# A change to a kernel

A Trainium2 kernel in raw Bass. Each change is traced through the code before it is run; then its result is given, and at the end why.

## The inputs

From the reference program:

~~~python
D_MODEL = 2048
BATCH = 1
SEQ = 256
DEPTH = 1
ATTN_HEAD_DIM = 64
D_ATTN = D_MODEL // 2
N_ATTN_HEADS = D_ATTN // ATTN_HEAD_DIM
ROT_DIM = ATTN_HEAD_DIM // 4
ROPE_THETA = 500000.0
DILATED_PATTERNS = ((128, 1), (512, 4), (2048, 16))
ATTN_BLOCK = 128
SSM_HEAD_DIM = 64
D_SSM = D_MODEL // 2
N_SSM_HEADS = D_SSM // SSM_HEAD_DIM
SSM_GROUPS = 4
SSM_STATE = 128
CONV_WIDTH = 4
SSD_CHUNK = 128
D_CONV = D_SSM + 2 * SSM_GROUPS * SSM_STATE
DT_MIN = 1e-3
DT_MAX = 1e-1
D_MIX = D_ATTN + D_SSM
D_IN = 3 * D_ATTN + D_SSM + D_CONV + N_SSM_HEADS
N_MEM = 256
N_CROSS_HEADS = 4
CROSS_HEAD_DIM = 128
D_CROSS = N_CROSS_HEADS * CROSS_HEAD_DIM
D_FF = 4 * D_MODEL
EPS = 1e-6
D_RNN = D_MODEL
RNN_BLOCKS = 16
RNN_BLOCK = D_RNN // RNN_BLOCKS
RNN_CONV = 4
LRU_C = 8.0
HEAD_DIM = 128
N_HEADS = D_MODEL // HEAD_DIM
N_KV_HEADS = 4
GROUP = N_HEADS // N_KV_HEADS
IDX_HEADS = 16
IDX_DIM = 64
TOPK_MAX = 256
Q_BLOCK = 128
ROPE_FRAC = 4
FFN_CONV = 3
LN_EPS = 1e-5
D_IN_2 = sum(SPLITS)
def setup_inputs(seed=0):
    out = dict(first_inputs(seed))
    for name, value in second_inputs(seed + 1).items():
        if name != "x":
            out[name + "_2"] = value
    return out
def setup_inputs(seed=0):
    import zlib
    import numpy as np
    out = dict(_drawn_inputs(seed))
    spreads = {}
    factors = {'g_cross': 6.183, 'g_mem': 4.419, 'g_cq': 4.916, 'g_ck': 6.498}
    for name, (base, spread) in spreads.items():
        noise = np.random.default_rng([zlib.crc32(name.encode()), seed]).standard_normal(out[name].shape)
        drawn = base * np.exp(spread * noise) if base else spread * noise
        out[name] = jnp.asarray(drawn.astype(out[name].dtype))
    for name, factor in factors.items():
        out[name] = (out[name] * factor).astype(out[name].dtype)
    return out
~~~

## The kernel

This version passes the check below. Parts that the changes do not touch are left out, as marked.

~~~python
from contextlib import ExitStack
import numpy as np
import concourse.bass as bass
from concourse import mybir
F32 = mybir.dt.float32
F32R = mybir.dt.float32r
I32 = mybir.dt.int32
ALU = mybir.AluOpType
ACT = mybir.ActivationFunctionType
AX_X = mybir.AxisListType.X
RAW = 5
RING = 4
# ... lines 13 to 60 left out
ROUNDS = [(0, 4), (4, 4), (8, 3)]
# ... lines 62 to 69 left out
    for job, c in (("z", 0), ("z", 1), ("q", 0), ("k", 0), ("v", 0), ("q", 1), ("k", 1), ("v", 1)):
# ... lines 71 to 75 left out
    for job in ("w_ck", "w_cq", "w_cv"):
# ... lines 77 to 89 left out
    for job, n in (("q2", 4), ("xr", 4), ("gr", 4), ("rnn", 4), ("att", 4), ("w_out2", 4)):
# ... lines 91 to 108 left out
class Bufs:
    def __init__(self, n, slots, wait):
        self.n, self.wait, self.load, self.booked, self.of, self.over = n, wait, [0] * slots, [], {}, {}
    def span(self, take, give):
        return range(take, max(give + self.wait, take + 1))
    def book(self, key, take, give, step, count):
        for t in self.span(take, give):
            self.load[t] += 1
            assert self.load[t] <= self.n, key
        self.booked.append((take, give, key, step, count))
    def settle(self):
        until, by = [0] * self.n, [None] * self.n
        for take, give, key, step, count in sorted(self.booked, key=lambda b: b[0]):
# ... lines 122 to 125 left out
class Plan:
    def __init__(self):
        self.grans = granules()
        self.at, self.slot, self.first, self.last = {}, [], {}, {}
        t = 0
        for g, (job, c, k, n) in enumerate(self.grans):
# ... lines 132 to 149 left out
        self.T, self.P, self.B = Bufs(NT, self.slots, 1), Bufs(NP, self.slots, 1), Bufs(NB, self.slots, 0)
    def end(self, job, c=0):
        return self.slot[self.last[job, c]]
    def count(self, job, c=0):
        return self.last[job, c] + 1
    def put(self, step, unit, slot):
        assert self.latest.get(step, 0) <= slot < self.slots, (step, unit, slot)
        self.latest[step] = slot
        self.count_of[step] = self.nth[step, unit] = self.count_of.get(step, 0) + 1
        self.due.setdefault(step, {}).setdefault(slot, []).append(unit)
# ... lines 160 to 182 left out
def norm_steps(P, n, sq):
    acc, add = None, 0
    for u, t in enumerate(sq):
# ... lines 186 to 192 left out
        else:
            was, add = add, max(t, add) + 1
            P.put(f"norm_add{n}", u, add)
            P.T.book(("norm", n, u), t, add, f"norm_add{n}", u)
            for s in range(was + 1, add + 1):
                P.T.load[s] += 1
    P.put(f"norm_add{n}", len(sq), add + 1)
    steps = ("norm_sum", "norm_rs") if n in (2, 3) else ("norm_sum", "norm_rs", "norm_spread", "norm_row")
    end = P.chain(add + 2, n, steps, (P.B, ("norm", n), "norm_sum", steps[-1]))
    for s in range(acc, add + 1):
        P.T.load[s] -= 1
    P.T.book(("norm", n, 0), acc, [t for t, x in P.due["norm_sum"].items() if n in x][0], "norm_sum", n + 1)
# ... lines 205 to 207 left out
def head_steps(P, u, t):
# ... lines 209 to 213 left out
    for H in heads(u):
        bufs += [(P.P, ("sm", H), "sm_max", "sm_tr"), (P.T, ("sm", H), "sm_copy", "sm_av"),
                 (P.B, ("sm_qk", H), "sm_qk", "sm_exp" if cross else "sm_max"),
                 (P.B, ("sm_tr", H), "sm_tr", "sm_copy"),
                 (P.B, ("sm_av", H), "sm_av", "co_l" if cross else "sm_out")]
    return P.chain(t, u, steps, *bufs, apart=("sm_tr",) if 4 <= u < 8 else ())
def ln_steps(P, l, job, c0, add, u0):
    e = [P.end(job, c0 + c) for c in range(4)]
# ... lines 222 to 234 stand in the diff
            P.T.book(("ln_sq", l, u), sq[u], acc, "ln_acc", 6 * l + u)
            if u == 1:
# ... lines 237 to 242 stand in the diff
    P.T.book(("ln_sq", l, 0), sq[0], s1, "ln_s1", l + 1)
    for u in (6, 7):
        P.T.book(("ln_sq", l, u), sq[u], late, "ln_s2", l + 1)
    for i, step in enumerate(("ln_s2", "ln_stat", "ln_rows")):
        P.put(step, l, late + i)
    P.B.book(("ln_s", l), s1, late + 10, *(("ln_y", 10) if l else ("ln_yw", 6)))
    P.B.book(("ln_mean2", l), late + 2, late + 5, "ln_meanrow", l + 1)
    for u in range(8):
# ... lines 251 to 257 left out
        if l == 0 and pool:
            P.T.book(("ln_y", l, u), take, t, "ln_hi", 2 * u + 2)
        else:
            end = t + 1 if l else t + 5
            P.put("ln_fin", (l, u), end)
            P.T.book(("ln_y", l, u), take, end, "ln_fin", P.count_of["ln_fin"])
def make_plan():
    P = Plan()
    E, T, B = P.end, P.T, P.B
# ... lines 267 to 270 left out
    for u in range(8):
        P.put("norm_sq0", u, 1 + u // 2)
        add = 7 + u // 3
        if u:
            P.put("norm_add0", u, add)
            T.book(("norm", 0, u), 1 + u // 2, add, "norm_add0", u)
    P.put("norm_add0", 8, add)
    rs = P.chain(add + 1, 0, ("norm_sum", "norm_rs", "norm_spread", "norm_row"), (B, ("norm", 0), "norm_sum", "norm_row"))
    T.book(("norm", 0, 0), 1, [t for t, x in P.due["norm_sum"].items() if 0 in x][0], "norm_sum", 1)
# ... lines 280 to 316 left out
    out, sq = [], []
# ... lines 318 to 326 left out
    sq = []
# ... lines 328 to 346 left out
    sq = []
# ... lines 348 to 408 left out
        P.chain(max([s for s, x in P.due["at_mul"].items() if u in x][0], P.slot[P.first["att", 3] + u]) + 1, u,
                ("mg_hi", "mg_lo"))
    ln_steps(P, 0, "w_out2", 0, "add2", 0)
# ... lines 412 to 424 left out
class Signals:
    def __init__(self, nc, ctx, plan):
        self.nc, self.ctx, self.plan, self.sems = nc, ctx, plan, {}
    def __getitem__(self, step):
        while step in SHARED:
            step = SHARED[step]
        if step not in self.sems:
            self.sems[step] = self.ctx.enter_context(self.nc.semaphore("s_" + step))
# ... lines 433 to 442 left out
    def wait_ge(self, sem, value):
        if self.seen.get(sem.name, 0) < value:
            self.seen[sem.name] = value
            self.e.wait_ge(sem, value)
# ... lines 447 to 463 left out
def program(nc, A):
    CL, CN = cst_layout()
    VL, VN = col_layout()
    P = make_plan()
    ctx = ExitStack()
    with ctx:
# ... lines 470 to 477 left out
        xg = sb("xg", [128, 16 + 4096])
        xT = xg[:, 16:].rearrange("p (f t) -> p f t", f=16)
        x_in = A["xg"][:, 16:].rearrange("p (f t) -> p f t", f=16)
# ... lines 481 to 541 left out
        def pair(x, u):
            return flat(x[:, 2 * u:2 * u + 2, :])
        def bank(job, c, b):
            return ps[2 * (P.chunks.index((job, c)) % 2) + b]
        def T(*key):
            return Ts[P.T.of[key]]
        def S(*key):
            return ps[4 + P.B.of[key]]
        def Pt(*key):
            return Ps[P.P.of[key]]
        def free_T(on, *key):
            if P.T.over[key]:
                on.wait_ge(*s(*P.T.over[key]))
# ... lines 555 to 557 left out
        def free_S(on, *key):
            if P.B.over[key]:
                on.wait_ge(*s(*P.B.over[key]))
        def root(i):
            return small[:, 16 * i:16 * i + 16]
        def weights(g):
# ... lines 564 to 569 left out
            name, chunk, first = {
# ... lines 571 to 577 left out
            if job == "w_down":
                c, first = c % 4, 8 * (c // 4)
            if job == "w_down2":
                c, first = c % 4, 2 * ROUNDS[c // 4][0]
            return A[name][chunk + c, first + k].rearrange("p k n -> p (k n)"), GRAN
        def slot(x, g):
# ... lines 584 to 616 left out
        sums = ("w_out_s", "w_out_a", "w_co", "w_down", "w_out2", "w_down2")
        def qk_of(j):
            c, t = j // 4, j % 2
            return (qT, kT)[j // 2 % 2][:, 4 * c:4 * c + 4, 128 * t:128 * t + 128], bank("qk"[j // 2 % 2], c, t), t
# ... lines 621 to 639 left out
            return (0, a), (a, a + 256)
        def sync(e):
            on = Waits(e)
            def load(g):
# ... lines 644 to 652 stand in the diff
            for f in range(4, 16, 2):
                e.dma_start(xT[:, f:f + 2, :], x_in[:, f:f + 2, :]).then_inc(s[f"x{f // 2}"], 16)
                if f // 2 < RAW:
                    load(f // 2)
            def lru_load(n):
                if n >= 4:
                    on.wait_ge(*s("lru_pe", n - 3))
                e.dma_start(lw[:, n % 4, :, :], A["lru"][n]).then_inc(s[f"lw{n % 4}"], 16)
            for t in range(P.slots):
# ... lines 662 to 667 left out
                if t == 3:
                    e.dma_start(cst[:, :], A["cst"]).then_inc(s["cst"], 16)
                    e.dma_start(cols[:, :], A["cols"]).then_inc(s["cols"], 16)
                    e.dma_start(cosA[:, 0:2].bitcast(I32), A["pos"]).then_inc(s["pos"], 16)
                if t == P.slot[P.first["v", 1]]:
                    on.wait_ge(*s("ssm_gain", 4))
                    for f in range(0, 16, 4):
                        e.dma_start(memT[:, f:f + 4, :], A["memT"][:, f:f + 4, :]).then_inc(s["mem"], 16)
                if t == P.slot[P.first["w_up", 0]]:
                    on.wait_ge(*s("mem_lo", 8))
                    on.wait_ge(*s("norm_sq2", 8))
                    e.dma_start(tab[:, :, :], A["tab"]).then_inc(s["tab"], 16)
# ... lines 680 to 685 left out
                for l, u in P("ln_fin", t):
                    if l == 1:
                        on.wait_ge(*s("ln_fin", P.nth["ln_fin", (l, u)]))
                        e.dma_start(A["out"][:, 2 * u:2 * u + 2, :], xT[:, 2 * u:2 * u + 2, :]).then_inc(s["out"], 16)
            on.wait_ge(s["out"], 128)
        def tensor(e):
# ... lines 692 to 699 left out
            def token_sums(out, c, src, n, start):
                for i in range(n):
                    for k in range(2):
                        m = mm(out[:, c + k:c + k + 1], src[:, i * 256 + k * 128:i * 256 + k * 128 + 128],
                               C("ones")[:, 0:1], start=(start and i == 0 and k == 0))
                return m
            def pair_over(job, c):
# ... lines 707 to 716 left out
                elif job == "w_out_s":
                    on.wait_ge(*s("adds", 2 * c + 2))
# ... lines 719 to 740 left out
                elif job == "gr":
                    on.wait_ge(*s("gr_gelu", 2 * c + 2))
                elif job == "rnn":
                    on.wait_ge(*s("rn_tanh", 2 * c + 2))
# ... lines 745 to 751 stand in the diff
                    on.wait_ge(*s("mu_taps", 2 * c + 2))
                else:
                    on.wait_ge(*s("add3", 2 * c + 2))
            def operand(job, c, k):
# ... lines 756 to 773 left out
                elif job == "w_out2" and c == 0:
# ... lines 775 to 777 left out
            def first_gran():
                out = (bank("xbc", 0, 0), bank("xbc", 0, 1))
                for i in range(2):
                    on.wait_ge(*s("x_lo", i + 1))
                    for h in range(2):
                        on.wait_ge(*part_done("lo", i, h))
                        for j in (2 * h, 2 * h + 1):
                            to = out[h][:, (j % 2) * 256:(j % 2) * 256 + 256]
                            for p, (w, o) in enumerate(((WH, XH), (WH, XL), (WL, XH))):
                                m = mm(to, tiles(slot(w, 0))[j][:, i, :], o[:, i, :], i == 0 and j % 2 == 0 and p == 0)
                m.then_inc(s["gemm"], 1)
            def gran(g):
                job, c, k, n = P.grans[g]
                q = P.chunks.index((job, c))
                if k == 0 and q >= 2:
                    pair_over(*P.chunks[q - 2])
                operand(job, c, k)
# ... lines 795 to 800 stand in the diff
                if job == "w_down2":
                    oh, ol = AH4, AL4
                if job == "w_out_s":
                    oh, ol = MH, ML
                passes = ((h, oh), (h, ol), (l, oh))
                out = (bank(job, c, 0), bank(job, c, 1))
# ... lines 807 to 816 left out
                elif job in ("q", "k", "v", "w_ck", "w_cq", "w_cv", "v2"):
                    for t in range(2):
                        to = out[t][:, :]
                        for i in range(2):
                            kt = (2 * k + i + 8) % 16 if job == "w_cq" else 2 * k + i
                            for p, (w, o) in enumerate(passes):
                                m = mm(to, o[:, kt, t * 128:t * 128 + 128], w[:, 512 * i:512 * i + 512],
                                       k == 0 and i == 0 and p == 0)
                elif g in halved or g + 1 in halved:
                    last = g in halved
                    if not last:
# ... lines 828 to 838 stand in the diff
                        m.then_inc(s["ln_half"], 1)
                    return
                elif g == 1 or job == "w_gate2" and c == 0:
                    for i in range(2):
# ... lines 843 to 847 left out
                        for j in range(4):
                            to = out[j // 2][:, (j % 2) * 256:(j % 2) * 256 + 256]
                            for p, (w, o) in enumerate(passes):
                                m = mm(to, tiles(w)[j][:, i, :], o[:, 2 * k + i, :],
                                       k == 0 and j % 2 == 0 and i == 0 and p == 0)
# ... lines 853 to 862 stand in the diff
                free_S(on, "norm", n)
                token_sums(S("norm", n), 0, T("norm", n, 0), 1, True).then_inc(s["norm_sum"], 1)
            def norm_spread(n):
                on.wait_ge(*s("norm_rs", n + 1))
# ... lines 867 to 869 left out
            def dt_rows(_):
                on.wait_ge(*s("dt_copy", 1))
                free_S(on, "dt_rows")
# ... lines 873 to 875 left out
            def dt_sums(_):
                out, dta = S("dt_sums"), dts[:, 4, :]
                on.wait_ge(*s("dt_end", 1))
                free_S(on, "dt_sums")
# ... lines 880 to 882 left out
            def xs_pe(g):
                out = S("xs", g)
                on.wait_ge(*s("xbc_silu", g + 1))
                free_S(on, "xs", g)
# ... lines 887 to 891 left out
            def cb_pe(g):
                out = S("cb", g)
                on.wait_ge(*s("xbc_silu", 7 + g // 2))
                free_S(on, "cb", g)
# ... lines 896 to 917 left out
            def ssm_sum(g):
                on.wait_ge(*s("ssm_sq", g + 1))
                free_S(on, "ssm", g)
                token_sums(S("ssm", g), 0, T("ssm", g), 2, True).then_inc(s["ssm_sum"], 1)
# ... lines 922 to 983 left out
            def kw_pe(_):
                kw, out, to = T("kw"), S("kw_dup"), S("kw_tr")
# ... lines 986 to 988 left out
                free_S(on, "kw_tr")
                for t in range(2):
                    m = tr(to[:, 80 * t:80 * t + 80], kw[0:80, t * 128:t * 128 + 128], 80)
                m.then_inc(s["kw_pe"], 1)
            def ix_qk(u):
# ... lines 994 to 996 left out
                for h in two_heads:
                    free_S(on, "ix", h)
# ... lines 999 to 1004 left out
            def lru_pe(u):
                for n in (2 * u, 2 * u + 1):
# ... lines 1007 to 1009 left out
                    free_S(on, "lru", n)
                    mm(out[:, 0:256], lw[:, n % 4, 0, :], xr[:, n, :])
                    mm(out[:, 256:512], lw[:, n % 4, 1, :], xr[:, n, :]).then_inc(s["lru_pe"], 1)
            def ln_mean(l):
                on.wait_ge(*(s("add2", 2) if l == 0 else s("add3", 18)))
                free_S(on, "ln_mean", l)
                token_sums(S("ln_mean", l), 0, flat(xT[:, 0:4, :]), 4, True).then_inc(s["ln_mean"], 1)
# ... lines 1017 to 1021 left out
            def ln_s1(l):
                out = S("ln_s", l)
                on.wait_ge(*s("ln_acc", 6 * l + 6))
                free_S(on, "ln_s", l)
                token_sums(out, 0, T("ln_x", l), 1, True)
# ... lines 1027 to 1039 stand in the diff
                    mm(out[:, 0:256], C("ones"), cst[:, a:a + 256])
            def ln_rows(l):
                on.wait_ge(*s("ln_stat", l + 1))
                for n, c in enumerate((8, 9, 10, 11)):
                    m = spread(S("ln_s", l)[:, 128 * n:128 * n + 128], stat[:, c:c + 1])
                m.then_inc(s["ln_rows"], 1)
                free_S(on, "ln_mean2", l)
# ... lines 1047 to 1106 left out
        def scalar(e):
            on = Waits(e)
            own = Tick(s["act"])
            def fn(out, x, func, **kw):
                return e.activation(out, x, func, **kw)
            def high(g):
                on.wait_ge(s[f"raw{g % RAW}"], 16 * (g // RAW + 1))
                if g >= RING:
                    on.wait_ge(s["gemm"], g - RING + 1)
# ... lines 1116 to 1118 left out
            def first_hi():
                for i in range(2):
                    on.wait_ge(s["x0" if i else "x0_first"], 16)
                    gain_high(XH, i, xT, "g_mix", i).then_inc(s["x_hi"], 1)
# ... lines 1123 to 1126 left out
            def second_hi():
                on.wait_ge(s["x1"], 16)
                for i in range(2):
                    gain_high(XH, 2 + i, xT, "g_mix", 2 + i).then_inc(s["x_hi"], 1)
                    on.wait_ge(s["raw1" if i else "raw1_first"], 16)
                    fn(second_half(slot(WH, 1), i), second_raw(i), ACT.Copy).then_inc(second_done("hi", i)[0], 1)
            def x_hi(f):
                on.wait_ge(s[f"x{f // 2}"], 16)
                for n in (f, f + 1):
                    gain_high(XH, n, xT, "g_mix", n).then_inc(s["x_hi"], 1)
            def norm_sq(n, u):
                x = (xT, qT, memT, xT, xT)[n]
                free_T(on, "norm", n, u)
                if n == 0:
                    if u == 0:
                        on.wait_ge(s["x0_first"], 16)
# ... lines 1143 to 1151 left out
                fn(T("norm", n, u)[:, :], pair(x, u), ACT.Square).then_inc(s[f"norm_sq{n}"], 1)
# ... lines 1153 to 1164 left out
            def xbc_tanh(u):
                on.wait_ge(*s("xbc_taps", u + 1))
                fn(T("xbc", u)[:, :], pair(xbc, u), ACT.Tanh).then_inc(s["xbc_tanh"], 1)
            def dt_copy(_):
                free_T(on, "dt")
                on.wait_ge(s["gemm"], P.count("dt"))
                fn(T("dt")[0:16, 0:256], bank("dt", 0, 0)[0:16, 0:256], ACT.Copy).then_inc(s["dt_copy"], 1)
# ... lines 1172 to 1178 left out
            def z_tanh(u):
                free_T(on, "z", u)
                on.wait_ge(*s("z_scale", u + 1))
                fn(T("z", u)[:, :], pair(zT, u), ACT.Tanh, scale=0.5).then_inc(s["z_tanh"], 1)
# ... lines 1183 to 1196 left out
            def ssm_sq(g):
                free_T(on, "ssm", g)
                on.wait_ge(*s("ssd_out", 2 * g + 2))
                fn(T("ssm", g)[:, :], pair(zT, g), ACT.Square).then_inc(s["ssm_sq"], 1)
# ... lines 1201 to 1209 left out
            def qk_sq(j):
                _, x, _ = qk_of(j)
                free_T(on, "qk", j)
                on.wait_ge(s["gemm"], P.count("qk"[j // 2 % 2], j // 4))
                fn(T("qk", j)[:, :], x[:, :], ACT.Square).then_inc(s["qk_sq"], 1)
# ... lines 1215 to 1219 left out
            def v_copy(u):
                c, t = u // 2, u % 2
                on.wait_ge(s["gemm"], P.count("v", c))
# ... lines 1223 to 1242 left out
            def sm_out(u):
                on.wait_ge(*s("sm_av", u + 1))
                if 8 <= u < 12:
                    on.wait_ge(s["gemm"], P.count("w_cv"))
# ... lines 1247 to 1249 left out
            def ma_hi(u):
                on.wait_ge(s["gemm"], P.count("v", 1))
# ... lines 1252 to 1254 left out
            def ca_hi(u):
                on.wait_ge(s["gemm"], P.count("v", 1) if u < 4 else P.count("w_out_a", 3))
                on.wait_ge(*s("adda", u + 1))
                gain_high(XH, (2 * u + 8) % 16, xT, "g_cross", 2 * u)
                gain_high(XH, (2 * u + 9) % 16, xT, "g_cross", 2 * u + 1).then_inc(s["ca_hi"], 1)
            def mem_hi(u):
                on.wait_ge(*s("ma_lo", 4))
                on.wait_ge(s["gemm"], P.count("w_out_s", 3))
                gain_high(AH2, 2 * u, memT, "g_mem", 2 * u)
                gain_high(AH2, 2 * u + 1, memT, "g_mem", 2 * u + 1).then_inc(s["mem_hi"], 1)
            def hn_sq(u):
                job = ("w_ck", "w_cq")[u]
                on.wait_ge(s["gemm"], P.count(job))
# ... lines 1268 to 1278 left out
            def cv_copy(t):
                on.wait_ge(*s("norm_rs", 3))
                on.wait_ge(s["gemm"], P.count("w_cv"))
                fn(cv[:, t, :], bank("w_cv", 0, t)[:, :], ACT.Copy, scale=rcol[:, 4 + t:5 + t]).then_inc(s["cv_copy"], 1)
            def ml_hi(u):
                on.wait_ge(*s("addc", u + 1))
                gain_high(XH, 2 * u, xT, "g_mlp", 2 * u)
                gain_high(XH, 2 * u + 1, xT, "g_mlp", 2 * u + 1).then_inc(s["ml_hi"], 1)
            def up_relu(u):
                free_T(on, "up", u)
                on.wait_ge(s["gemm"], P.count("w_up", u // 2))
                fn(T("up", u)[:, :], bank("w_up", u // 2, u % 2)[:, :], ACT.Relu).then_inc(s["up_relu"], 1)
            def up_hi(u):
                f = 2 * (u % 8)
                on.wait_ge(s["gemm"], P.count("w_co", 3) if u < 8 else P.count("w_down", 4 * (u // 8) - 1))
                on.wait_ge(*s("up_sq", u + 1))
                fn(AH2[:, f:f + 2, :], two(T("up", u)), ACT.Copy).then_inc(s["up_hi"], 1)
            def x3_hi(u):
                on.wait_ge(s["gemm"], P.count("w_up", 15))
                on.wait_ge(*s("dn", 25 + u))
                fn(XH[:, 2 * u:2 * u + 2, :], xT[:, 2 * u:2 * u + 2, :], ACT.Copy).then_inc(s["x3_hi"], 1)
# ... lines 1300 to 1305 left out
            def qi_copy(u):
                on.wait_ge(s["gemm"], P.count("qi", u // 2))
                fn(pair(qi, u), bank("qi", u // 2, u % 2)[:, :], ACT.Copy).then_inc(s["qi_copy"], 1)
            def kw_copy(_):
                free_T(on, "kw")
                on.wait_ge(s["gemm"], P.count("kiwi"))
                fn(T("kw")[0:80, 0:256], bank("kiwi", 0, 0)[0:80, 0:256], ACT.Copy).then_inc(s["kw_copy"], 1)
# ... lines 1313 to 1322 left out
            def v2_copy(t):
                on.wait_ge(s["gemm"], P.count("v2"))
                fn(v2[:, t, :], bank("v2", 0, t)[:, :], ACT.Copy).then_inc(s["v2_copy"], 1)
            def xr_tap(u):
                b = bank("xr", u // 2, u % 2)
                on.wait_ge(s["gemm"], P.count("xr", u // 2))
# ... lines 1329 to 1357 left out
            def gr_sq(u):
                free_T(on, "gr", u)
                on.wait_ge(s["gemm"], P.count("gr", u // 2))
                fn(T("gr", u)[:, :], bank("gr", u // 2, u % 2)[:, :], ACT.Square).then_inc(s["gr_sq"], 1)
            def gr_tanh(u):
                b = T("gr", u)
                on.wait_ge(*s("gr_poly", u + 1))
                fn(b[:, :], b[:, :], ACT.Tanh, scale=float(np.sqrt(2.0 / np.pi))).then_inc(s["gr_tanh"], 1)
            def rn_tanh(u):
                free_T(on, "rn", u)
                on.wait_ge(s["gemm"], P.count("rnn", u // 2))
                fn(T("rn", u)[:, :], bank("rnn", u // 2, u % 2)[:, :], ACT.Tanh, scale=0.5).then_inc(s["rn_tanh"], 1)
            def at_tanh(u):
                free_T(on, "at", u)
                on.wait_ge(s["gemm"], P.count("att", u // 2))
                fn(T("at", u)[:, :], bank("att", u // 2, u % 2)[:, :], ACT.Tanh, scale=0.5).then_inc(s["at_tanh"], 1)
            def mg_hi(u):
                on.wait_ge(s["gemm"], P.first["att", 3] + u + 1)
                on.wait_ge(*s("at_mul", u + 1))
                fn(XH[:, 2 * u:2 * u + 2, :], xr[:, 2 * u:2 * u + 2, :], ACT.Copy, scale=0.5).then_inc(s["mg_hi"], 1)
            def ln_shiftrow(l):
# ... lines 1379 to 1387 stand in the diff
                fn(rb[:, 3, :], S("ln_mean2", l)[:, 0:256], ACT.Copy).then_inc(s["ln_meanrow"], 1)
            def weighed(l, u):
                y = T("ln_y", l, u)
                on.wait_ge(*s("ln_sub", P.nth["ln_yw", (l, u)]))
                for n in range(2):
                    f = 2 * u + n
                    m = fn(xT[:, f, :], y[:, 256 * n:256 * n + 256], ACT.Identity, scale=V(("ln1_g", "ln2_g")[l], f),
                           bias=V(("ln1_b", "ln2_b")[l], f))
                return m
            def ln_hi(u):
                y = T("ln_y", 0, u)
                on.wait_ge(s["gemm"], P.count("w_out2", 3))
                if u == 0:
                    ln_meanrow(0)
                if u in ON_POOL[0]:
                    weighed(0, u).then_inc(*own.up())
                    on.wait_ge(*own.now)
                    fn(XH[:, 2 * u:2 * u + 2, :], xT[:, 2 * u:2 * u + 2, :], ACT.Copy).then_inc(s["ln_hi"], 2)
# ... lines 1406 to 1410 left out
            def ln_fin(l, u):
# ... lines 1412 to 1419 left out
                for n in range(2):
                    f = 2 * u + n
                    on.wait_ge(*s("ln_y", 2 * P.nth["ln_y", (l, u)] + n - 1))
                    m = fn(xT[:, f, :], y[:, 256 * n:256 * n + 256], ACT.Identity, bias=V(("ln1_b", "ln2_b")[l], f))
                m.then_inc(s["ln_fin"], 1)
            def gt_tap(u):
                x, y = bank("w_gate2", u // 2, u % 2), T("gt", u)
                free_T(on, "gt", u)
                on.wait_ge(s["gemm"], P.count("w_gate2", u // 2))
# ... lines 1429 to 1433 left out
            def gt_tanh(u):
                free_T(on, "gt_tanh", u)
                on.wait_ge(*s("gt_taps", u + 1))
                fn(T("gt_tanh", u)[:, :], T("gt", u)[:, :], ACT.Tanh).then_inc(s["gt_tanh"], 1)
            def mu_tap(u):
                x, y = bank("w_lin2", u // 2, u % 2), T("mu", u)
                free_T(on, "mu", u)
                on.wait_ge(s["gemm"], P.count("w_lin2", u // 2))
# ... lines 1442 to 1446 left out
            def mu_hi(u):
                r = u // 8
                f = 2 * (u - 2 * ROUNDS[r][0])
                if r:
# ... lines 1451 to 1460 stand in the diff
                x_hi(f)
                high(f // 2)
            for t in range(P.slots):
                for u in P("ln_hi", t):
# ... lines 1465 to 1471 left out
                for l, u in P("ln_sq", t):
                    ln_sq(l, u)
# ... lines 1474 to 1574 left out
        def gpsimd(e):
# ... lines 1576 to 1588 left out
            def ln_acc(l, u):
                x, q = T("ln_x", l), T("ln_sq", l, 0)
                if u > 1:
                    on.wait_ge(*s("ln_acc", 6 * l + u - 1))
                if u == 6:
# ... lines 1594 to 1600 stand in the diff
                add(q[:, :], q[:, :], T("ln_sq", l, u)[:, :]).then_inc(s["ln_acc"], 1)
            def ln_sub(l, u):
                y = two(T("ln_y", l, u))
                on.wait_ge(*s("ln_meanrow", l + 1))
# ... lines 1605 to 1615 left out
        def vector(e):
            on = Waits(e)
            own = Tick(s["dve"])
            def tt(out, a, b, op):
                return e.tensor_tensor(out, a, b, op)
# ... lines 1621 to 1629 left out
            def gain_low(oh, ol, to, src, gain, f):
                return stt(ol[:, to, :], src[:, f, :], V(gain, f), f32(oh[:, to, :]), ALU.mult, ALU.subtract)
            def pair_low(oh, ol, f, src):
                return tt(ol[:, f:f + 2, :], src, f32(oh[:, f:f + 2, :]), ALU.subtract)
            def first_lo():
                for i in range(2):
                    on.wait_ge(s["x_hi"], i + 1)
                    gain_low(XH, XL, i, xT, "g_mix", i).then_inc(s["x_lo"], 1)
# ... lines 1638 to 1641 left out
            def second_lo():
                for i in range(2):
                    on.wait_ge(s["x_hi"], i + 3)
                    gain_low(XH, XL, 2 + i, xT, "g_mix", 2 + i).then_inc(s["x_lo"], 1)
# ... lines 1646 to 1648 left out
            def x_lo(f):
                for n in (f, f + 1):
                    on.wait_ge(s["x_hi"], n + 1)
                    gain_low(XH, XL, n, xT, "g_mix", n).then_inc(s["x_lo"], 1)
# ... lines 1653 to 1721 left out
            def xbc_scale(u):
                free_T(on, "xbc", u)
                on.wait_ge(*s("norm_row", 1))
                on.wait_ge(s["gemm"], P.count("xbc", u // 2))
                tt(two(T("xbc", u)), two(bank("xbc", u // 2, u % 2)), twice(rb[:, 0, :]), ALU.mult).then_inc(s["xbc_scale"], 1)
# ... lines 1727 to 1730 left out
            def xbc_silu(u):
                on.wait_ge(*s("xbc_tanh", u + 1))
                stt(pair(xbc, u), T("xbc", u)[:, :], 1.0, pair(xbc, u), ALU.add, ALU.mult).then_inc(s["xbc_silu"], 1)
# ... lines 1734 to 1786 left out
            def z_scale(u):
                on.wait_ge(s["gemm"], P.count("z", u // 2))
                tt(zT[:, 2 * u:2 * u + 2, :], two(bank("z", u // 2, u % 2)), twice(rb[:, 0, :]), ALU.mult).then_inc(
                    s["z_scale"], 1)
            def z_silu(u):
                on.wait_ge(*s("z_tanh", u + 1))
                stt(pair(zT, u), T("z", u)[:, :], 1.0, pair(zT, u), ALU.add, ALU.mult).then_inc(s["z_silu"], 1)
# ... lines 1794 to 1934 left out
            def adds(u):
                on.wait_ge(s["gemm"], P.count("w_out_s", u // 2))
                tt(pair(xT, u), pair(xT, u), bank("w_out_s", u // 2, u % 2)[:, :], ALU.add).then_inc(s["adds"], 1)
# ... lines 1938 to 1941 left out
            def adda(u):
                free_T(on, "adda", u)
                on.wait_ge(*s("norm_row", 2))
                on.wait_ge(s["gemm"], P.count("w_out_a", u // 2))
                add_scaled(u, T("adda", u), bank("w_out_a", u // 2, u % 2), rb[:, 1, :]).then_inc(s["adda"], 1)
            def ca_lo(u):
                on.wait_ge(*s("ca_hi", u + 1))
                gain_low(XH, XL, (2 * u + 8) % 16, xT, "g_cross", 2 * u)
                gain_low(XH, XL, (2 * u + 9) % 16, xT, "g_cross", 2 * u + 1).then_inc(s["ca_lo"], 1)
# ... lines 1951 to 1974 left out
            def addc(u):
                on.wait_ge(s["gemm"], P.count("w_co", u // 2))
                tt(pair(xT, u), pair(xT, u), bank("w_co", u // 2, u % 2)[:, :], ALU.add).then_inc(s["addc"], 1)
            def ml_lo(u):
                on.wait_ge(*s("ml_hi", u + 1))
                gain_low(XH, XL, 2 * u, xT, "g_mlp", 2 * u)
                gain_low(XH, XL, 2 * u + 1, xT, "g_mlp", 2 * u + 1).then_inc(s["ml_lo"], 1)
            def up_sq(u):
                b = T("up", u)
                on.wait_ge(*s("up_relu", u + 1))
                stt(b[:, :], bank("w_up", u // 2, u % 2)[:, :], 0.0, b[:, :], ALU.max, ALU.mult).then_inc(s["up_sq"], 1)
# ... lines 1986 to 1988 left out
            def dn(u):
                free_T(on, "dn", u)
                on.wait_ge(*s("norm_row", 3))
                on.wait_ge(s["gemm"], P.count("w_down", u // 2))
                add_scaled(u % 8, T("dn", u), bank("w_down", u // 2, u % 2), rb[:, 0, :]).then_inc(s["dn"], 1)
            def x3_lo(u):
                on.wait_ge(*s("x3_hi", u + 1))
                pair_low(XH, XL, 2 * u, xT[:, 2 * u:2 * u + 2, :]).then_inc(s["x3_lo"], 1)
# ... lines 1997 to 2071 left out
            def rq(u):
                x, p, job, c = (k2, u, "k2", 0) if u < 2 else (q2, u - 2, "q2", u // 2 - 1)
                y, b, to = two(bank(job, c, u % 2)), two(T("rq", u)), x[:, 2 * p:2 * p + 2, :]
                free_T(on, "rq", u)
                on.wait_ge(s["tab"], 16)
                on.wait_ge(s["gemm"], P.count(job, c))
                for o, i in ((slice(0, 32), slice(32, 64)), (slice(32, 64), slice(0, 32))):
                    tt(b[o, :, :], y[i, :, :], tab[i, 1, :].unsqueeze(1).to_broadcast([32, 2, 256]), ALU.mult)
                tt(to, y, twice(tab[:, 0, :]), ALU.mult).then_inc(*own.up())
                on.wait_ge(*own.now)
                tt(to[0:64, :, :], to[0:64, :, :], b[0:64, :, :], ALU.add).then_inc(s["rq"], 1)
# ... lines 2083 to 2112 left out
            def gr_poly(u):
# ... lines 2114 to 2117 left out
                tt(b, b, bank("gr", u // 2, u % 2)[:, :], ALU.mult).then_inc(s["gr_poly"], 1)
            def gr_gelu(u):
                b = T("gr", u)[:, :]
                on.wait_ge(*s("gr_tanh", u + 1))
                stt(b, b, 1.0, bank("gr", u // 2, u % 2)[:, :], ALU.add, ALU.mult).then_inc(s["gr_gelu"], 1)
            def gr_mul(u):
                on.wait_ge(*s("gr_gelu", u + 1))
                on.wait_ge(*s("lru_scan", u + 1))
                stt(pair(xr, u), T("gr", u)[:, :], 0.5, pair(xr, u), ALU.mult, ALU.mult).then_inc(s["gr_mul"], 1)
            def rn_mul(u):
                on.wait_ge(*s("rn_tanh", u + 1))
                on.wait_ge(*s("gr_mul", u + 1))
                stt(pair(xr, u), T("rn", u)[:, :], 1.0, pair(xr, u), ALU.add, ALU.mult).then_inc(s["rn_mul"], 1)
            def at_mul(u):
# ... lines 2132 to 2134 left out
                stt(b, b, 1.0, pair(q2, u), ALU.add, ALU.mult).then_inc(*own.up())
                on.wait_ge(*own.now)
                on.wait_ge(*s("rn_mul", u + 1))
                tt(pair(xr, u), b, pair(xr, u), ALU.add).then_inc(s["at_mul"], 1)
# ... lines 2139 to 2145 left out
            def ln_shift(l, u):
                x = xT[:, 2 * u:2 * u + 2, :]
                on.wait_ge(*s("ln_shiftrow", l + 1))
                if u < 2 or l == 1:
                    m = tt(x, x, twice(rb[:, 2, :]), ALU.subtract)
                else:
# ... lines 2152 to 2157 stand in the diff
                else:
                    on.wait_ge(s["gemm"], P.count("w_out2", u // 2))
                if u < 2:
                    m = stt(x, x, ALPHA, b, ALU.mult, ALU.add)
                else:
                    on.wait_ge(*s("ln_shift", u + 1))
                    m = tt(x, x, b, ALU.add)
                m.then_inc(s["add2"], 1)
            def ln_stat(l):
                x = S("ln_s", l)
# ... lines 2168 to 2178 left out
            def ln_y(l, u):
                g, rows, y = ("ln1_g", "ln2_g")[l], S("ln_s", l), halves_of(T("ln_y", l, u))
                free_T(on, "ln_y", l, u)
                on.wait_ge(*s("ln_rows", l + 1))
                done = []
                for n in range(2):
                    f = 2 * u + n
                    stt(y[n], xT[:, f, :], V(g, f), rows[:, 0:256], ALU.mult, ALU.mult).then_inc(*own.up())
# ... lines 2187 to 2191 left out
            def ln_yw(l, u):
                free_T(on, "ln_y", l, u)
                on.wait_ge(*s("ln_rows", l + 1))
                tt(two(T("ln_y", l, u)), xT[:, 2 * u:2 * u + 2, :], twice(S("ln_s", l)[:, 0:256]),
                   ALU.mult).then_inc(s["ln_yw"], 1)
            def ln_lo(u):
                y = halves_of(T("ln_y", 0, u))
                if u in ON_POOL[0]:
                    on.wait_ge(*s("ln_hi", 2 * u + 2))
                    pair_low(XH, XL, 2 * u, xT[:, 2 * u:2 * u + 2, :]).then_inc(s["ln_lo"], 2)
# ... lines 2202 to 2207 left out
            def gt_taps(u):
                on.wait_ge(*s("gt_tap", u + 1))
                taps = [[V("ffn_wg", w * 44 + 2 * u + k) for w in range(3)] for k in range(2)]
                later_taps(halves_of(bank("w_gate2", u // 2, u % 2)), halves_of(T("gt", u)), taps).then_inc(s["gt_taps"], 1)
# ... lines 2212 to 2215 left out
            def mu_taps(u):
                on.wait_ge(*s("mu_tap", u + 1))
                taps = [[V("ffn_wu", w * 44 + 2 * u + k) for w in range(3)] for k in range(2)]
                later_taps(halves_of(bank("w_lin2", u // 2, u % 2)), halves_of(T("mu", u)), taps).then_inc(s["mu_taps"], 1)
# ... lines 2220 to 2223 left out
                tt(b, b, T("gt", u)[:, :], ALU.mult).then_inc(s["mu_mul"], 1)
            def mu_lo(u):
                on.wait_ge(*s("mu_hi", u + 1))
                pair_low(AH4, AL4, 2 * (u - 2 * ROUNDS[u // 8][0]), two(T("mu", u))).then_inc(s["mu_lo"], 1)
# ... lines 2228 to 2234 stand in the diff
                    if u in ON_POOL[0]:
                        on.wait_ge(*s("ln_hi", 2 * u + 2))
                    else:
                        on.wait_ge(*s("ln_fin", P.nth["ln_fin", (0, u)]))
                    m = stt(x, x, ALPHA, b, ALU.mult, ALU.add)
                else:
                    if u >= 18:
                        on.wait_ge(*s("ln_shift", u - 7))
                    m = tt(x, x, b, ALU.add)
                m.then_inc(s["add3"], 1)
            on.wait_ge(s["x0_first"], 16)
# ... lines 2246 to 2250 left out
            for t in range(P.slots):
# ... lines 2252 to 2265 left out
                for l, u in P("ln_shift", t):
                    ln_shift(l, u)
                for u in P("ln_mu", t):
                    ln_mu(u)
                for u in P("add3", t):
                    add3(u)
# ... lines 2272 to 2417 left out
    def put(name, v):
        a, w = CL[name]
        c[:, a:a + w] = v
# ... lines 2421 to 2458 left out
def kernel(**inputs):
# ... lines 2460 to 2462 left out
    I = {k: np.asarray(v) for k, v in inputs.items()}
# ... lines 2464 to 2510 left out
    feed, A = {}, {}
    for name, a in arrays.items():
        feed[f"in_{name}"] = a
        A[name] = nc.dram_tensor(f"in_{name}", a.shape, _mybir.dt.from_np(a.dtype), kind="ExternalInput").ap()
    A["out"] = nc.dram_tensor("out_0", (128, 16, 256), _mybir.dt.float32, kind="ExternalOutput").ap()
# ... lines 2516 to 2519 left out
~~~

## The check

Each version is built for the chip and then run in the instruction-level simulator with its race detector on. The run must end, and the outputs must be finite and agree with the reference within bounds. A version can fail by a data race, a semaphore race, a deadlock, NaN or inf, wrong values, a read of memory that it has not written, or a refusal by the build. The simulator fills memory that was never written with NaN and refuses most reads of bytes that still belong to an earlier tile.

## Change 1, to the kernel above

~~~diff
--- before.py
+++ after.py
@@ -222,13 +222,14 @@
     t = P.chain(e[0] + 3, l, ("ln_mean", "ln_mu", "ln_mrow", "ln_shiftrow"),
                 (P.B, ("ln_mean", l), "ln_mean", "ln_shiftrow"))
     shift = [t + 1 + u // 2 for u in range(8)]
-    adds = [max(e[u // 2] + (u != 6), shift[u] + 1 if u > 1 else 0) for u in range(8)]
+    adds = [max(e[u // 2] + (u != 6 and not (u == 7 and l == 0)), shift[u] + 1 if u > 1 else 0) for u in range(8)]
     sq = [max(adds[u], shift[u]) + (u < 6) for u in range(8)]
     acc = sq[0] + 1
-    for u in range(8):
-        P.put("ln_shift", (l, u), shift[u])
-        P.put(add, u0 + u, adds[u])
-        P.put("ln_sq", (l, u), sq[u])
+    for u in range(8 if l else 9):
+        if u < 8:
+            P.put("ln_shift", (l, u), shift[u])
+        P.put(add, u0 + u, adds[min(u, 7)])
+        P.put("ln_sq", (l, u), sq[min(u, 7)])
         if 1 <= u < 6:
             acc = max(acc, sq[u]) + 1
             P.put("ln_acc", (l, u), acc)
@@ -237,6 +238,8 @@
                 one = acc
     P.put("ln_acc", (l, 6), acc + 1)
     s1 = max(acc + 3, e[3] - 1)
+    if l == 0:
+        P.B.book(("ln_tile",), P.slot[P.first["w_out2", 3]], e[3] + 1, "add2", 9)
     late = max(s1 + 1, sq[7] + 1)
     P.put("ln_s1", l, s1)
     P.T.book(("ln_x", l), one, s1, "ln_s1", l + 1)
@@ -644,9 +647,9 @@
                 src, w = weights(g)
                 e.dma_start(raw[:, g % RAW, 0:w], src).then_inc(s[f"raw{g % RAW}"], 16)
             src = weights(0)[0]
-            e.dma_start(xg[:, 0:272], A["xg"][:, 0:272]).then_inc(s["x0_first"], 16)
             e.dma_start(raw[:, 0, 0:512], src[:, 0:512]).then_inc(s["raw0_first"], 16)
             e.dma_start(raw[:, 0, 512:1024], src[:, 512:1024]).then_inc(s["raw0"], 16)
+            e.dma_start(xT[:, 2:4, :], x_in[:, 2:4, :]).then_inc(s["x1"], 16)
             src = weights(1)[0]
             e.dma_start(raw[:, 1, 0:512], src[:, 0:512]).then_inc(s["raw1_first"], 16)
             e.dma_start(raw[:, 1, 512:1024], src[:, 512:1024]).then_inc(s["raw1"], 16)
@@ -745,7 +748,7 @@
                 elif job == "att":
                     on.wait_ge(*s("at_tanh", 2 * c + 2))
                 elif job == "w_out2":
-                    on.wait_ge(*s("add2", 2 * c + 2))
+                    on.wait_ge(*s("add2", 2 * c + 2 + c // 3))
                 elif job == "w_gate2":
                     on.wait_ge(*s("gt_taps", 2 * c + 2))
                 elif job == "w_lin2":
@@ -795,6 +798,7 @@
                 if g > 1:
                     on.wait_ge(s["lo"], g + 1)
                 h, l = slot(WH, g), slot(WL, g)
+                apart = (job, c) == ("w_out2", 3)
                 oh, ol = XH, XL
                 if job in ("w_ck", "w_cv", "w_co", "w_down"):
                     oh, ol = AH2, AL2
@@ -828,11 +832,18 @@
                         on.wait_ge(s["lo"], g + 2)
                     for j in (2, 3) if last else (0, 1):
                         to = out[j // 2][:, (j % 2) * 256:(j % 2) * 256 + 256]
+                        if apart and j == 3:
+                            to = S("ln_tile")[:, 0:256]
                         for gr in (g - 1, g) if last else (g, g + 1):
                             kt, gh, gl = 2 * P.grans[gr][2], slot(WH, gr), slot(WL, gr)
                             for i in range(2):
                                 for w, o in ((gh, oh), (gh, ol), (gl, oh)):
                                     m = mm(to, tiles(w)[j][:, i, :], o[:, kt + i, :], False)
+                            if job == "w_out2" and j == 3 and gr < g:
+                                ln_s2_squares()
+                        if job == "w_out2" and j == 2:
+                            m.then_inc(s["ln_half"], 1)
+                            ln_s2_sums()
                     if last:
                         m.then_inc(s["gemm"], 2)
                     else:
@@ -853,10 +864,13 @@
                 else:
                     for j in range(4):
                         to = out[j // 2][:, (j % 2) * 256:(j % 2) * 256 + 256]
+                        if apart and j == 3:
+                            to = S("ln_tile")[:, 0:256]
+                            free_S(on, "ln_tile")
                         for i in range(2):
                             for p, (w, o) in enumerate(passes):
                                 m = mm(to, tiles(w)[j][:, i, :], o[:, 2 * k + i, :],
-                                       k == 0 and j % 2 == 0 and i == 0 and p == 0)
+                                       k == 0 and (j % 2 == 0 or apart and j == 3) and i == 0 and p == 0)
                 m.then_inc(s["gemm"], 1)
             def norm_sum(n):
                 on.wait_ge(*s(f"norm_add{n}", NORM_PAIRS[n]))
@@ -1027,13 +1041,24 @@
                 token_sums(out, 2, T("ln_sq", l, 0), 1, False).then_inc(s["ln_s1"], 1)
             def ln_s2(l):
                 out = S("ln_s", l)
-                for u in (6, 7):
-                    on.wait_ge(*(s("add2", u + 1) if l == 0 else s("add3", 17 + u)))
+                for u in (7, 8) if l == 0 else ():
+                    on.wait_ge(*s("add2", u + 1))
+                    token_sums(out, 0, xT[:, u + 7, :], 1, False)
+                    on.wait_ge(*s("ln_sq", u + 1))
+                    m = token_sums(out, 2, T("ln_sq", 0, 7)[:, 256 * (u - 7):256 * (u - 7) + 256], 1, False)
+                for u in (6, 7) if l else ():
+                    on.wait_ge(*s("add3", 17 + u))
                     token_sums(out, 0, pair(xT, u), 2, False)
-                    on.wait_ge(*s("ln_sq", 8 * l + u + 1))
+                    on.wait_ge(*s("ln_sq", 9 + u + 1))
                     m = token_sums(out, 2, T("ln_sq", l, u), 2, False)
                 m.then_inc(s["ln_s2"], 1)
                 keep_busy(l, 4)
+            def ln_s2_sums():
+                on.wait_ge(*s("add2", 7))
+                token_sums(S("ln_s", 0), 0, pair(xT, 6), 2, False)
+            def ln_s2_squares():
+                on.wait_ge(*s("ln_sq", 7))
+                token_sums(S("ln_s", 0), 2, T("ln_sq", 0, 6), 2, False)
             def keep_busy(l, n):
                 a, out = CL["ident"][0], bank(*(("w_down2", 10) if l else ("w_gate2", 0)), 0)
                 for _ in range(n):
@@ -1379,9 +1404,14 @@
                 on.wait_ge(*s("ln_mrow", l + 1))
                 fn(rb[:, 2, :], S("ln_mean", l)[:, 0:256], ACT.Copy).then_inc(s["ln_shiftrow"], 1)
             def ln_sq(l, u):
-                free_T(on, "ln_sq", l, u)
                 on.wait_ge(*(s("add2", u + 1) if l == 0 else s("add3", 17 + u)))
-                on.wait_ge(*s("ln_shift", 8 * l + u + 1))
+                if u < 8:
+                    free_T(on, "ln_sq", l, u)
+                    on.wait_ge(*s("ln_shift", 8 * l + u + 1))
+                if l == 0 and u > 6:
+                    a = 256 * (u - 7)
+                    fn(T("ln_sq", 0, 7)[:, a:a + 256], xT[:, u + 7, :], ACT.Square).then_inc(s["ln_sq"], 1)
+                    return
                 fn(T("ln_sq", l, u)[:, :], pair(xT, u), ACT.Square).then_inc(s["ln_sq"], 1)
             def ln_meanrow(l):
                 on.wait_ge(*s("ln_meanrow_pe", l + 1))
@@ -1451,10 +1481,10 @@
                     on.wait_ge(s["gemm"], P.count("w_down2", 4 * r - 1))
                 on.wait_ge(*s("mu_mul", u + 1))
                 fn(AH4[:, f:f + 2, :], two(T("mu", u)), ACT.Copy).then_inc(s["mu_hi"], 1)
+            e.dma_start(xg[:, 0:272], A["xg"][:, 0:272]).then_inc(s["x0_first"], 16)
+            e.dma_start(xT[:, 1, :], x_in[:, 1, :]).then_inc(s["x0"], 16)
             on.wait_ge(s["zero"], 1)
             fn(stat[:, 0:1], small[:, 0:1], ACT.Copy)
-            e.dma_start(xT[:, 1, :], x_in[:, 1, :]).then_inc(s["x0"], 16)
-            e.dma_start(xT[:, 2:4, :], x_in[:, 2:4, :]).then_inc(s["x1"], 16)
             first_hi()
             second_hi()
             for f in range(4, 8, 2):
@@ -1594,7 +1624,7 @@
                     add(x[:, 0:256], x[:, 0:256], x[:, 256:512])
                     add(q[:, 0:256], q[:, 0:256], q[:, 256:512]).then_inc(s["ln_acc"], 1)
                     return
-                on.wait_ge(*s("ln_sq", 8 * l + u + 1))
+                on.wait_ge(*s("ln_sq", 9 * l + u + 1))
                 if u == 1:
                     free_T(on, "ln_x", l)
                 add(x[:, :], pair(xT, 0) if u == 1 else x[:, :], pair(xT, u))
@@ -2152,6 +2182,12 @@
                     m = stt(x, x, ALPHA, twice(rb[:, 2, :]), ALU.mult, ALU.subtract)
                 m.then_inc(s["ln_shift"], 1)
             def add2(u):
+                if u > 6:
+                    x, b = xT[:, u + 7, :], (bank("w_out2", 3, 1) if u == 7 else S("ln_tile"))[:, 0:256]
+                    on.wait_ge(*((s["ln_half"], 2) if u == 7 else (s["gemm"], P.count("w_out2", 3))))
+                    on.wait_ge(*s("ln_shift", 8))
+                    tt(x, x, b, ALU.add).then_inc(s["add2"], 1)
+                    return
                 x, b = pair(xT, u), bank("w_out2", u // 2, u % 2)[:, :]
                 if u == 6:
                     on.wait_ge(s["ln_half"], 1)
@@ -2228,7 +2264,7 @@
             def add3(u):
                 x, b = pair(xT, u % 8), bank("w_down2", u // 2, u % 2)[:, :]
                 if u == 22:
-                    on.wait_ge(s["ln_half"], 2)
+                    on.wait_ge(s["ln_half"], 3)
                 else:
                     on.wait_ge(s["gemm"], P.count("w_down2", u // 2))
                 if u < 8:
~~~

### Trace

1. Inventory, in diff order.
- `adds[7]` for l=0 moves to slot `e[3]`. The l=0 loop puts nine `add2` and nine `ln_sq` units, with eight `ln_shift`.
- A PSUM booking `ln_tile` is released by `add2` 9.
- Sync now loads x1. Scalar now loads x0_first and x0.
- `pair_over` for w_out2 waits 2c+2+c//3.
- `apart` sends j=3 of (w_out2, 3) to `S("ln_tile")`. The halved branch gains an `ln_half` increment plus `ln_s2_sums` and `ln_s2_squares`.
- `ln_s2`, `ln_sq`, `ln_acc`, `add2` and the `ln_half` wait in `add3` are renumbered.

2. Plan arithmetic. Assume one gran per slot and eight grans per chunk, so e = E, E+8, E+16, E+24. The slot table is left out. With a shift start near E+8, the adds are about E+1, E+1, E+10, E+10, E+17, E+17, E+24 and E+24. `sq` is about E+9, 9, 11, 11, 18, 18, 24, 24. `acc` goes 10, 11, 12, 13, 19, 20. Then s1 = max(E+23, E+23) = E+23, and late = max(E+24, E+25) = E+25. Slots stay non-decreasing within each step, and units 7 and 8 share one slot, so the assert in `put` holds for these puts.

3. Do the counts agree? `add2` has 9 units, and (w_out2, 3) waits 6+2+1 = 9; c=0..2 wait 2, 4, 6. `ln_sq` has 9 units for l=0. For l=1, `ln_acc` waits 9+u+1 and `ln_s2` waits 9+u+1, both right. `ln_shift` keeps 8 per l, so `8 * l + u + 1` is right. The release count 9 in the `ln_tile` booking is the last `add2` unit.

4. `ln_half`. The first half (j 0, 1) ends with increment 1, and `add2(6)` waits 1. In the last half, j=2 raises it to 2, and `add2(7)` waits 2. For w_down2 the j=2 line is skipped, its first half gives 3, and `add3(22)` waits 3. The old constants 1 and 2 show exactly one halved pair per job. All increments come from TensorE matmuls, which complete in program order, so no wait can be met by another increment.

5. Who writes ln_tile first, and with which flag? At k=0, j=3, `k == 0 and (j % 2 == 0 or apart and j == 3)` is true for i=0, p=0, so the bank's bits are cleared and the output overwritten. Later grans accumulate into it. The last pair uses `start=False` and the same redirection. Bank 1 of the chunk still gets its start at j=2. Its columns 256:512 are now unused, and `add2(7)` reads only `[:, 0:256]`. `free_S` is called before the first write. The tile index 4*3+j gives f=14 for j=2 and f=15 for j=3, matching `xT[:, u + 7, :]` for u=7 and 8.

6. PSUM collisions. The Trainium skill's PSUM page says two engines on the same bank and quadrant collide even at disjoint columns. While VectorE reads bank 1 in `add2(7)`, could TensorE be writing it? After the j=2 increment TensorE writes only `ln_s` and `ln_tile`, so it cannot. `add2(6)` reads bank 0, which was finished at the first half. `add2(8)` reads `ln_tile` after `gemm` reaches the count of the chunk, whose increment sits on the last j=3 matmul. The next chunk in these banks waits for `add2` 9, and the next holder of the `ln_tile` bank gets the same release.

7. Do the sums added inside the gran reach `ln_s` before its clearing `start`? `ln_s1` carries the only `start=True` and sits at E+23 by step 2, one slot before the last gran at E+24. The sums therefore accumulate behind it. If acc+3 exceeded e[3]-1 the order could break; with these numbers both equal E+23. The chain length is left out, but shift only affects early units, and acc is set by the unit-4 square at E+18.

8. Is each contribution counted once? Pairs 0..5 come through `ln_x` and the accumulated squares. Pair 6 comes through `ln_s2_sums` (columns 0, 1) and `ln_s2_squares` (columns 2, 3). f=14 and f=15 come in `ln_s2` at u=7 and 8. The tile `ln_sq` 7 gets its halves at a=0 and a=256, and `ln_s2` reads the same halves after `ln_sq` 8 and 9. `xT` f=14 is read after `add2` 8 and f=15 after `add2` 9. All bytes are written before being read.

9. Deadlock inside the last gran. TensorE, before finishing, waits for `add2` 7 and `ln_sq` 7. `add2(6)` needs `ln_half` 1 (first half, already issued) and `ln_shift` 7. `ln_sq(0,6)` needs `add2` 7 and its tile. `add2(8)` and `ln_sq(0,8)` need the whole gran but come after unit 6 on their queues. `ln_s2_squares` waits on 7 only, so units 7 and 8 are not in the cycle.

10. Could weight conversion sit in front of unit 6? `high(g)` waits `gemm >= g - RING + 1`. With last gran G, `high(G+3)` needs gemm G, but gran G-1 posts nothing until G posts 2. If `high(G+3)` or its low counterpart stood before `ln_sq(0,6)` or `add2(6)`, a cycle would arise. In the scalar loop the printed order puts `ln_hi` and `ln_sq` near the head of a slot. Where the conversions stand is left out (lines 1465 to 1471 and 1474 to 1574, and the vector loop), so this is an open risk and no printed line makes the cycle.

11. `ln_s2_squares` sits between two accumulations of j=3, but in another bank, so its bits do not touch `ln_tile`. `m` is reassigned by the gr=G matmuls before `then_inc(s["gemm"], 2)`, and j=2's `m` has only its own increment. The nested functions are defined before the calls run.

12. Tile space. `ln_sq` 7 is taken one slot earlier and `late` moves by one too. `ln_x` and `ln_sq` 0 are given at E+23, so two tiles are free around E+24. PSUM: at E+17..E+24 the printed bookings are `ln_tile` and, from E+23, `ln_s`; no printed booking fills the rest.

13. DMA moves. x0_first, x0 and x1 each still get one 16 increment. Scalar's DMAs are issued before its first wait, and columns 0:272 do not overlap f=1 or f=2..3. Readers wait on `x0_first`, `x0` and `x1` as before. Plain DMA from the scalar queue is legal.

14. Weighing. Counts, flags, banks and sums all close. The riskiest new access is `add2(7)` reading bank 1 in the middle of the gran, closed by the redirection of j=3 to `ln_tile`. The chief remaining doubt is the queue position in step 10, a possible deadlock. The forecast is a pass.

Verdict before the run: it passes the check (chance of passing: 77 in 100).

### Result

The version passed the check.

## Why change 1 passed

A near version failed with a data race:

~~~text
PsumBankConflict: PSUM bank conflict (core 0): DVE READ(ps1) and the earlier PE WRITE(ps1) both use PSUM bank 1, partitions 0-31, and nothing orders them: the earlier instruction is PE instruction #15016 and engine DVE is only synchronized with PE instructions through #15006.
Prior Instruction I-18898 :  PE Matmult out=[dt.float32@ps1_set+256:[[512, 128], [1, 256]]] in=[dt.float32r@XH_set+3328:[[4096, 128], [1, 256]], dt.float32r@WL_set+2112:[[4480, 128], [1, 128]]] start_tensor_calc=False stop_tensor_calc=True tile_size=(128, 128) tile_position=(0, 0) 
[cut]
~~~

From that version to this one:

~~~diff
--- before.py
+++ after.py
@@ -239,4 +239,6 @@
     P.put("ln_acc", (l, 6), acc + 1)
     s1 = max(acc + 3, e[3] - 1)
+    if l == 0:
+        P.B.book(("ln_tile",), P.slot[P.first["w_out2", 3]], e[3] + 1, "add2", 9)
     late = max(s1 + 1, sq[7] + 1)
     P.put("ln_s1", l, s1)
@@ -797,4 +799,5 @@
                     on.wait_ge(s["lo"], g + 1)
                 h, l = slot(WH, g), slot(WL, g)
+                apart = (job, c) == ("w_out2", 3)
                 oh, ol = XH, XL
                 if job in ("w_ck", "w_cv", "w_co", "w_down"):
@@ -830,4 +833,6 @@
                     for j in (2, 3) if last else (0, 1):
                         to = out[j // 2][:, (j % 2) * 256:(j % 2) * 256 + 256]
+                        if apart and j == 3:
+                            to = S("ln_tile")[:, 0:256]
                         for gr in (g - 1, g) if last else (g, g + 1):
                             kt, gh, gl = 2 * P.grans[gr][2], slot(WH, gr), slot(WL, gr)
@@ -860,8 +865,11 @@
                     for j in range(4):
                         to = out[j // 2][:, (j % 2) * 256:(j % 2) * 256 + 256]
+                        if apart and j == 3:
+                            to = S("ln_tile")[:, 0:256]
+                            free_S(on, "ln_tile")
                         for i in range(2):
                             for p, (w, o) in enumerate(passes):
                                 m = mm(to, tiles(w)[j][:, i, :], o[:, 2 * k + i, :],
-                                       k == 0 and j % 2 == 0 and i == 0 and p == 0)
+                                       k == 0 and (j % 2 == 0 or apart and j == 3) and i == 0 and p == 0)
                 m.then_inc(s["gemm"], 1)
             def norm_sum(n):
@@ -2176,5 +2184,5 @@
             def add2(u):
                 if u > 6:
-                    x, b = xT[:, u + 7, :], bank("w_out2", 3, 1)[:, 256 * (u - 7):256 * (u - 7) + 256]
+                    x, b = xT[:, u + 7, :], (bank("w_out2", 3, 1) if u == 7 else S("ln_tile"))[:, 0:256]
                     on.wait_ge(*((s["ln_half"], 2) if u == 7 else (s["gemm"], P.count("w_out2", 3))))
                     on.wait_ge(*s("ln_shift", 8))
~~~

The fragile place is `add2(7)`. It reads the first 256 columns of `bank("w_out2", 3, 1)` once `ln_half` reaches 2, which is before TensorE has done the j=3 matmuls of the last granule pair. In the near version those matmuls wrote columns 256 to 511 of that same bank. The message shows this: a DVE read of ps1 against a PE write at `ps1_set+256`, PE instruction #15016, with DVE synchronized only through #15006. The later matmul has nothing ordering it against the read. #15006 is likely the j=2 matmul that increments `ln_half`.

The deciding rule is in the message and in the skill's PSUM page: two engines may not touch one bank and quadrant unordered, even at disjoint columns.

Here `to = S("ln_tile")[:, 0:256]` moves j=3 to another bank in both the ordinary and the halved branch. The term `apart and j == 3` gives that bank its own start at k=0. `free_S(on, "ln_tile")` orders its first write after the previous holder. `add2(8)` reads it only after `gemm` reaches `P.count("w_out2", 3)`. The booking ends with `add2` 9, which `pair_over` also requires through `2 * c + 2 + c // 3`, giving 9 at c=3.

On a chip. No chip run of this version is shown, and a pass in the simulator leaves that open.

The trace in hindsight. The forecast was right, and step 6 decided it: it named the bank shared at disjoint columns and the redirection that separates the engines. Recounted: the waits 2, 4, 6, 9; nine `ln_sq` units for l=0; `ln_half` 1, 2, 3; and acc+3 = e[3]-1 = E+23 under the assumed slots.

Steps 2 and 7 rested on an assumed slot table, step 12 on left-out bookings, and step 10 on left-out conversion order. For this build the pass settles the possible cycle of step 10, the order of `ln_s1` before the sums that accumulate onto it, and the room for `ln_tile`.

To carry over. When a reader is let in on part of a PSUM bank before a matmul group ends, check which bank every later matmul writes; disjoint columns are not enough, and a tile moved to its own bank needs its own start (or, on trn2, a memset to 0 and no start on any of its matmuls), a free wait if the bank had a previous holder, and a release if it has a next one.
